# A change to a kernel

A Trainium2 kernel in raw Bass. Each change is traced through the code before it is run; then its result is given, and at the end why.

## The inputs

From the reference program:

~~~python
D_MODEL = 1024
BATCH = 1
SEQ = 1024
DEPTH = 1
ATT_HEADS = 8
HEAD_DIM = 64
D_ATT = ATT_HEADS * HEAD_DIM
Q_BLOCK = 128
ATT_SCALE = HEAD_DIM ** -0.5
FORGET_BIAS_MEAN = 2.0
D_CONV = 256
CONV_WIDTH = 31
POOL_WINDOWS = (2, 4, 8, 16)
N_POOL = len(POOL_WINDOWS)
POOL_GROUP = 64
D_POOL = N_POOL * POOL_GROUP
D_MIX = D_ATT + D_CONV + D_POOL
D_IN = 3 * D_ATT + ATT_HEADS + 2 * D_CONV + D_POOL
D_FF = 2816
FFN_CONV_WIDTH = 3
EPS = 1e-6
NEG = -1e30
DA_HEADS = 4
DA_QK = DA_HEADS * 2 * HEAD_DIM
DA_V = DA_HEADS * 2 * HEAD_DIM
NA_HEADS = 8
NA_W = NA_HEADS * HEAD_DIM
GRID_W = 64
NA_ROWS = 8
NA_COLS = 16
D_FF_2 = int(math.ceil(8 * D_MODEL / 3 / 256) * 256)
IN_COLS = 2 * DA_QK + DA_V + 3 * NA_W + 2 * D_MODEL
NEG_2 = -1e30
_drawn_inputs = setup_inputs
def setup_inputs(seed=0):
    out = dict(first_inputs(seed))
    for name, value in second_inputs(seed + 1).items():
        if name != "x":
            out[name + "_2"] = value
    return out
def setup_inputs(seed=0):
    import zlib
    import numpy as np
    out = dict(_drawn_inputs(seed))
    spreads = {}
    factors = {'norm1_g': 2.802,
     'q_norm_g': 8.0,
     'k_norm_g': 8.0,
     'conv_ln_g': 12.213,
     'conv_ln_b': 11.513,
     'norm2_g': 3.092,
     'lambda_q1_2': 8.0,
     'subln_w_2': 23.155,
     'rpb_2': 25.915,
     'post_mix_w_2': 19.899,
     'pre_ffn_w_2': 13.922,
     'post_ffn_w_2': 27.422,
     'conv_dw_b': 4.28}
    for name, (base, spread) in spreads.items():
        noise = np.random.default_rng([zlib.crc32(name.encode()), seed]).standard_normal(out[name].shape)
        drawn = base * np.exp(spread * noise) if base else spread * noise
        out[name] = __import__('jax').numpy.asarray(drawn.astype(out[name].dtype))
    for name, factor in factors.items():
        out[name] = (out[name] * factor).astype(out[name].dtype)
    return out
~~~

## The kernel

This version passes the check below. Parts that the changes do not touch are left out, as marked.

~~~python
from collections import namedtuple
from contextlib import ExitStack
import numpy as np
import concourse.bass as bass
from concourse import mybir
F32 = mybir.dt.float32
F32R = mybir.dt.float32r
ALU = mybir.AluOpType
ACT = mybir.ActivationFunctionType
P = 128
NTOK = 1024
NT = 8
EPS = 1e-6
NEG = -1e30
NFF = 22
# ... lines 16 to 27 left out
C_ID, C_MASK, C_ONE, C_BLK, C_INV, C_EPS, C_IW, C_SEL = 0, 128, 256, 384, 386, 418, 419, 424
NCST = 432
HALF = [slice(0, 512), slice(512, 1024)]
# ... lines 31 to 44 left out
def weight_tiles():
# ... lines 46 to 60 left out
    t += [("wa", n, 512) for n in range(NT)]
    t += [("wb", n, 512) for n in range(NT)]
# ... lines 63 to 70 left out
TILE = {(name, key): s for s, (name, key, _) in enumerate(TILES)}
# ... lines 72 to 76 left out
    for s, (name, key, _) in enumerate(TILES):
# ... lines 78 to 88 left out
EVENTS = gemm_events()
GEM = {ev: n + 1 for n, ev in enumerate(EVENTS)}
GEM_END = [max(n for (s, _), n in GEM.items() if s == t) for t in range(len(TILES))]
LOW = {}
def low_engines():
    count = {"d": 0, "p": 0}
    g0, wb0 = TILE["w2in", ("g", 0)], TILE["wb", 0]
# ... lines 96 to 98 left out
        LOW[s] = (on, count[on])
low_engines()
SEMAPHORES = """
    aev apo bev bh bl bqs brc brn brv brw bsph bspl bsq bst bvt cc cuc cum dcst dcum dev dg0 dg1 dinv dld0 dld1
    dld2 dld3 dnck0 dnck1 dpl0 dpl1 dqs0 dqs1 dsp0 dsp1 dsp2 dsp3 dstk0 dstk1 dstk2 dsum dtab0 dtab1 dum dx2
# ... lines 104 to 111 stand in the diff
    def __init__(self, queue, ins):
        self.queue, self.ins = queue, ins
    def then_inc(self, sem, n=1):
        self.ins.then_inc(sem, n)
        self.queue.counted(sem, n)
class Queue:
    def __init__(self, e):
        self.e, self.met, self.count, self.own = e, {}, {}, None
    def wait_ge(self, sem, n):
        if n > 0 and self.met.get(id(sem), 0) < n:
            self.met[id(sem)] = n
            self.e.wait_ge(sem, n)
# ... lines 124 to 129 left out
    def act(self, out, in_, func, **kw):
        return Issued(self, self.e.activation(out, in_, func, **kw))
    def tt(self, out, a, b, op):
        return Issued(self, self.e.tensor_tensor(out, a, b, op))
    def stt(self, out, a, s, b, op0, op1):
        return Issued(self, self.e.scalar_tensor_tensor(out=out, in0=a, scalar=s, in1=b, op0=op0, op1=op1))
    def ts(self, out, a, s1, s2, op0, op1=None):
        if s2 is None:
            return Issued(self, self.e.tensor_scalar(out, a, s1, None, op0))
        return Issued(self, self.e.tensor_scalar(out, a, s1, s2, op0, op1))
    def negmax(self, out, a, b, low, scale=1.0):
        return Issued(self, self.e.tensor_tensor_reduce(out=out, in0=a, in1=b, scale=-scale, scalar=3.0e38, op0=ALU.add,
                                                        op1=ALU.min, accum_out=low))
    def dot(self, out, a, b, total):
        return Issued(self, self.e.tensor_tensor_reduce(out=out, in0=a, in1=b, scale=1.0, scalar=0.0, op0=ALU.mult,
# ... lines 145 to 157 left out
    def dma(self, out, in_):
        out, in_ = [x.bitcast(F32) if x.dtype == F32R else x for x in (out, in_)]
        return Issued(self, self.e.dma_start(out, in_))
class Area:
    def __init__(self, nc, lo, hi):
        self.nc, self.lo, self.at, self.hi = nc, lo, lo, hi
    def get(self, name, shape, dt=F32):
        size = int(np.prod(shape[1:])) * 4
        Area.made += 1
        t = self.nc.alloc_sbuf_tensor_at(f"{name}_{Area.made}", list(shape), dt, offset=self.at)
# ... lines 168 to 171 left out
class Program:
    def __init__(self, nc, io, ctx):
        self.nc, self.io, self.S = nc, io, Sems(*[ctx.enter_context(nc.semaphore("s_" + n)) for n in SEMAPHORES])
        full = Area(nc, BASE, TOP)
        self.vec = full.get("vec", [P, NVEC])
        self.cst = full.get("cst", [P, NCST])
# ... lines 178 to 183 left out
        self.wh = full.get("wh", [P, 2, 1024], F32R)
# ... lines 185 to 189 left out
        self.ident = self.cst[:, C_ID:C_ID + 128]
        self.ones = self.cst[:, C_ONE:C_ONE + 128]
        self.epsc = self.cst[:, C_EPS:C_EPS + 1]
        self.blk = self.cst[:, C_BLK:C_BLK + 2]
# ... lines 194 to 206 left out
        self.scolN = small[:, 16:32]
# ... lines 208 to 228 left out
        w.at = mark
# ... lines 230 to 234 left out
        w.at = nacc_end + 7 * 4096
# ... lines 236 to 238 left out
        w.at = mark
# ... lines 240 to 258 left out
        w.at = mark
        self.cv1 = [w.get("cv", [P, NTOK]) for _ in range(2)]
        w.at = fmark
# ... lines 262 to 269 left out
        w.at = gap_lo + 26 * 1024
# ... lines 271 to 278 left out
        self.gt = [gap.get("gt", [P, NTOK]) for _ in range(2)]
        last = Area(nc, tab_lo, TOP)
        mid = Area(nc, va_lo, pt_hi)
        self.tabS = [last.get("tabS", [P, 1664]), mid.get("tabS", [P, 1664])]
        self.mcN = last.get("mc", [P, 128], F32R)
# ... lines 284 to 289 stand in the diff
        self.XT = [mid.get("XT", [P, 512]) for _ in range(4)]
        self.sqh = mid.get("sqh", [P, 512])
        self.YSN = [mid.get("YS", [P, NTOK]) for _ in range(2)]
        self.RBN = mid.get("RBc", [P, NTOK])
        a, b, c = self.stk2
        self.qk3 = [(c[0], c[1]), (a[1], a[2]), (b[0], b[1])]
        self.km3 = [(c[2], a[0]), (b[2], qm1)]
# ... lines 297 to 300 left out
        w.at = lo + 76 * 1024
        self.ga = [w.get("ga", [P, NTOK]) for _ in range(8)]
        w.at = mark
# ... lines 304 to 307 left out
        self.sqT = [self.sq3[0][:, c] for c in HALF]
        late = [Area(nc, at, at + 4096).get("wt", [P, 1024], F32R) for at in (w.at - 12288, w.at - 4096)]
        w.at = lo + 4096
# ... lines 311 to 314 left out
        places = [(late[0][:, :], late[1][:, :])] + [(self.UH2[:, i, :], self.UL2[:, i, :]) for i in (4, 5)]
        places.append((self.wh[:, LAST8 % 2, :], self.wl[:, LAST8 % 2, :]))
        self.wlast = [(h[:, c], l[:, c]) for h, l in places for c in HALF]
# ... lines 318 to 323 left out
    def w_load(self, q, s):
        name, key, w = TILES[s]
        if s >= 2:
            q.wait_ge(self.S.wlP if LOW[s - 2][0] == "p" else self.S.wlD, LOW[s - 2][1])
# ... lines 328 to 333 left out
    def w_halves(self, s):
        if s >= LAST8:
            return self.wlast[s - LAST8]
        return self.wh[:, s % 2, 0:TILES[s][2]], self.wl[:, s % 2, 0:TILES[s][2]]
    def w_freed(self, q, s):
        if s >= LAST8:
            q.wait_ge(self.S.gem, GEM_END[TILE["down2", (3, 7)] if s < LAST8 + 6 else LAST8 - 2])
        elif s >= 2:
            q.wait_ge(self.S.gem, GEM_END[s - 2])
    def w_high(self, q, s):
        w = TILES[s][2]
        q.wait_ge(self.S.raw0 if s % 2 == 0 else self.S.raw1, 16 * (s // 2 + 1))
        self.w_freed(q, s)
        q.act(self.w_halves(s)[0], self.raw[:, s % 2, 0:w], ACT.Copy).then_inc(self.S.wh)
    def w_low(self, q, s):
        w = TILES[s][2]
        h, l = self.w_halves(s)
        q.wait_ge(self.S.wh, s + 1)
        q.tt(l, self.raw[:, s % 2, 0:w], f32(h), ALU.subtract).then_inc(self.S.wlP if LOW[s][0] == "p" else self.S.wlD)
    def w_ready(self, q, s):
        q.wait_ge(self.S.wlP if LOW[s][0] == "p" else self.S.wlD, LOW[s][1])
        return self.w_halves(s)
    def half_product(self, q, s, hi, lo, nk, half, b, m=P, ready=None, ks=None, first=True, last=True, aside=None):
        h, l = self.w_ready(q, s)
        out, c = self.bank(b)[0:m, :], HALF[half]
        ks = list(range(nk)) if ks is None else ks
# ... lines 360 to 368 left out
        if last:
            t.then_inc(self.S.gem)
            assert q.count[id(self.S.gem)] == GEM[s, half if (s, half) in GEM else 0]
    def product(self, q, s, hi, lo, nk, pr, m=P, ready=None, ks=None, aside=None):
        for half in range(2):
            self.half_product(q, s, hi, lo, nk, half, 2 * pr + half, m, ready, ks, True, True, aside)
# ... lines 375 to 378 left out
    def norm_sqrt(self, q, n, w):
        q.wait_ge(self.S.nst, n)
        q.wait_ge(self.S.nrc, n - 1)
        q.act(self.scol[:, 0:w], self.bank(7)[:, 0:w], ACT.Sqrt, bias=self.epsc, scale=1.0 / 1024).then_inc(self.S.nsq)
# ... lines 383 to 385 left out
    def norm_rows(self, q, n, col, t0, t1):
        q.wait_ge(self.S.nrc, n)
        for t in range(t0, t1):
            i = q.mm(self.pair(2)[:, t * 128:t * 128 + 128], col[:, t - t0:t - t0 + 1].to_broadcast([P, P]), self.ident,
# ... lines 390 to 418 left out
    def turned(self, b, w):
# ... lines 420 to 423 left out
    def turned_copy(self, q, pt, n, c, w, q0, tail):
        q.wait_ge(self.S.tr, n + 1)
        q.wait_ge(self.S.pv, tail)
        out = pt[:, c:c + w, q0:q0 + 128]
        if n % 2 == 0:
            q.act(out, self.turned(4, w), ACT.Copy).then_inc(self.S.pta)
        else:
            q.copy(out, self.turned(5, w)).then_inc(self.S.ptd)
    def value_part(self, q, sweep, kc, acts, b0, free, s, between=None):
        h, l = self.w_ready(q, s)
        for t in range(4):
# ... lines 435 to 448 left out
            if kc == 3 or t == 3:
                i.then_inc(self.S.gem)
# ... lines 451 to 467 left out
    def a_done(self, q, name):
        q.wait_ge(self.S.gem, GEM[self.a_tile(name), 1])
    def pe_a(self, q):
        S = self.S
        q.wait_ge(S.dcst, 32)
        def win(name, m=P, n=None):
# ... lines 474 to 479 left out
            self.product(q, self.a_tile(name), self.Ah, self.Al, 8, self.a_pair(name), m, lambda k: q.wait_ge(S.xl, k + 1),
# ... lines 481 to 510 left out
        q.wait_ge(S.xacc, 7)
# ... lines 512 to 537 left out
        for kc in range(4):
            if kc == 1:
                q.wait_ge(S.tap, 62)
                q.wait_ge(S.vt, 4)
# ... lines 542 to 574 left out
    def act_a(self, q):
        S = self.S
        q.wait_ge(S.dcst, 32)
        q.act(self.idR[:, :], self.ident, ACT.Copy).then_inc(S.idr)
        q.act(self.maskR[:, :], self.cst[:, C_MASK:C_MASK + 128], ACT.Copy).then_inc(S.idr)
        for k in range(NT):
            x = self.xin[k % 3][:, :]
            q.wait_ge(self.dld(k % 3), 16 * (k // 3 + 1))
            q.act(self.Ah[k], x, ACT.Copy, scale=self.V("g1", k)).then_inc(S.xh)
            if k == 0:
                self.w_high(q, 0)
                q.act(self.acc1[:, :], x, ACT.Square).then_inc(S.xs)
            else:
                q.wait_ge(S.xacc, k - 2)
                q.act(self.sq1[k % 2][:, :], x, ACT.Square).then_inc(S.xs)
        q.wait_ge(S.dsp0, 16)
        q.wait_ge(S.dsp1, 16)
# ... lines 592 to 607 left out
        def scale_root(n):
            q.wait_ge(S.qst, n + 1)
            q.wait_ge(S.qrc, n)
            q.act(self.scol[:, 0:16], self.bank(7)[:, 0:16], ACT.Sqrt, bias=self.epsc, scale=1.0 / 64).then_inc(S.qsqrt)
# ... lines 612 to 617 left out
        def pool_out(n):
            q.wait_ge(S.po, n + 1)
            q.act(self.pout[n][:, :], self.pair(self.a_pair(f"po{n}")), ACT.Copy, scale=self.V("psc", n)).then_inc(S.apo)
        def value(tok):
            s = TILE["wv", (tok // 4, 3)]
            q.wait_ge(S.gem, GEM[s, tok % 4])
            q.wait_ge(S.po, 2)
            q.act(self.V1[:, tok, :, 1:65], self.bank(tok).rearrange("p (h d) -> p h d", d=64), ACT.Copy,
                  scale=self.rc8[:, tok:tok + 1]).then_inc(S.vt)
# ... lines 627 to 638 left out
        q.act(e1, e1, ACT.Exp, scale=-1.0).then_inc(S.fga)
# ... lines 640 to 685 left out
        for j in range(2):
            q.wait_ge(S.lny, j + 1)
            q.act(self.cacc[j][:, :], self.cacc[j][:, :], ACT.Silu, bias=self.V("lnb", j),
                  scale=self.V("lng", j)).then_inc(S.lnc2)
# ... lines 690 to 706 left out
        S = self.S
# ... lines 708 to 866 left out
        S = self.S
# ... lines 868 to 879 left out
        after = {7: [0], 8: [1], 9: [2], 12: [3], 13: [4], 14: [5], 16: [6], 18: [7]}
# ... lines 881 to 892 left out
        S = self.S
# ... lines 894 to 922 left out
        S = self.S
# ... lines 924 to 940 left out
        S = self.S
# ... lines 942 to 946 left out
        S = self.S
# ... lines 948 to 955 left out
        S = self.S
# ... lines 957 to 963 left out
    def max_rows(self, q, h):
        S = self.S
# ... lines 966 to 968 left out
        shape = [64, 8, 128]
        rows = self.bank(4)[64:128, 0:128].unsqueeze(1).to_broadcast(shape)
        sel = self.cst[64:128, C_SEL:C_SEL + 8].unsqueeze(2).to_broadcast(shape)
        q.tt(qm[64:128, :].rearrange("p (b t) -> p b t", t=128), rows, sel, ALU.mult).then_inc(S.qmr)
    def pe_att1(self, q):
        S = self.S
# ... lines 975 to 1013 left out
        S = self.S
# ... lines 1015 to 1042 left out
        S = self.S
# ... lines 1044 to 1077 left out
    def pool_att1(self, q):
        S = self.S
        q.wait_ge(S.gem, GEM_END[TILE["pw", 1]])
        q.memset(f32(self.stk1[2][2][:, :]), 1.0).then_inc(S.kone)
        for h in range(8):
            a = 64 * (h % 2)
            row = 64 - h % 2
# ... lines 1085 to 1097 left out
        S = self.S
# ... lines 1099 to 1123 left out
        S = self.S
# ... lines 1125 to 1139 left out
        S = self.S
# ... lines 1141 to 1158 left out
        S = self.S
# ... lines 1160 to 1178 left out
        S = self.S
# ... lines 1180 to 1184 left out
        S = self.S
# ... lines 1186 to 1195 left out
        part, i = step
# ... lines 1197 to 1207 left out
        S = self.S
# ... lines 1209 to 1240 left out
    def act_ff1(self, q):
        S = self.S
        def evac(x):
# ... lines 1244 to 1254 left out
            elif part == "v":
                q.wait_ge(S.uev, 2 * i + 2)
                q.wait_ge(S.ul, i)
                q.act(self.cv1[1][:, :], self.ub[1][:, 2:2 + NTOK], ACT.Copy,
                      scale=self.V("fdw", 3 * (NFF + i) + 2)).then_inc(S.ucv)
# ... lines 1260 to 1289 left out
        S = self.S
# ... lines 1291 to 1346 left out
        S = self.S
# ... lines 1348 to 1362 left out
        S = self.S
# ... lines 1364 to 1372 left out
        for part in range(2):
# ... lines 1374 to 1388 left out
    def act_proj2(self, q):
        S = self.S
# ... lines 1391 to 1401 left out
        for tag, sweep, kc in self.SWEEPS2:
            s = TILE["w2v", (tag, sweep, kc)]
            self.w_high(q, s + 1)
            for t in range(4 if kc == 3 else 0):
# ... lines 1406 to 1409 left out
                sc = self.rc8[:, tok:tok + 1]
                if tag == "b":
                    q.act(self.VB[:, tok, :, 1:65], self.bank(tok).rearrange("p (h d) -> p h d", d=64), ACT.Copy,
                          scale=sc).then_inc(S.bvt)
# ... lines 1414 to 1417 left out
    def dve_proj2(self, q):
        S = self.S
        for n, key in enumerate(self.PROJ2):
# ... lines 1421 to 1428 left out
            scale = {"qa": 0.125 * 4.0 ** key[1], "qb": 0.125}
# ... lines 1430 to 1438 left out
        at = VEC["lam"][0]
# ... lines 1440 to 1450 left out
        S = self.S
# ... lines 1452 to 1458 left out
        S = self.S
# ... lines 1460 to 1471 left out
    def gate_steps(self, q, u, k0, k1):
        S = self.S
        n, half = u // 2, u % 2
# ... lines 1475 to 1483 left out
        if k1 == 8:
            i.then_inc(S.gem)
            assert q.count[id(S.gem)] == GEM[s, half]
    def pe_att2(self, q):
        S = self.S
        def score(u):
            h, i = u // 8, u % 8
            for c in range(2):
# ... lines 1492 to 1495 left out
                self.scores(q, self.stk2[g % 3], i * 128, 0, NTOK, c).then_inc(S.sc)
# ... lines 1497 to 1501 left out
        def value(w):
# ... lines 1503 to 1505 left out
            q.wait_ge(S.ya, w)
# ... lines 1507 to 1509 left out
            m.then_inc(S.pv)
# ... lines 1511 to 1521 left out
    def act_att2(self, q):
        S = self.S
        def exps(u):
            for c in range(2):
# ... lines 1526 to 1529 left out
                q.act(p, p, ACT.Exp, bias=m[:, 0:1], scale=-1.0, accum_out=total).then_inc(S.ex)
        def copied(w):
            q.wait_ge(S.pv, w + 1)
            q.wait_ge(S.dqs0, 256)
            q.wait_ge(S.dqs1, 256)
            q.wait_ge((S.dya0, S.dya1)[w % 2], 16 * (w // 2))
            q.act(self.y2[w % 2][:, :], self.bank(6)[:, 0:256], ACT.Copy).then_inc(S.ya)
        def copies(u):
            self.turned_copy(q, self.PT2, self.CN2 + 2 * u, 0, 4, u % 2 * 128, u // 2)
        def gate_half(u):
            n, half = u // 2, u % 2
            q.wait_ge(S.gem, GEM[TILE["w2in", ("g", n)], half])
            q.wait_ge(S.dqs1, 256)
            q.wait_ge((S.dg0, S.dg1)[n % 2], 16 * (n // 2))
            q.act(self.gt[n % 2][:, HALF[half]], self.bank(7), ACT.Copy).then_inc(S.gtc)
# ... lines 1545 to 1563 left out
    def dve_att2(self, q):
        S = self.S
        def maxes(u):
            h, i = u // 8, u % 8
            for c in range(2):
                j = u % 2 * 2 + c
                m, at = self.mxc[:, 4 * j:4 * j + 4], 896 - 128 * i
                q.wait_ge(S.sc, 64 + 2 * u + c + 1)
# ... lines 1572 to 1603 left out
    def pool_att2(self, q):
        S = self.S
        for u in range(32):
# ... lines 1607 to 1612 left out
            q.tt(gt[:, HALF[half]], gt[:, HALF[half]], self.RB[:, HALF[half]], ALU.mult).then_inc(S.gtm)
# ... lines 1614 to 1616 left out
            if u == 26:
                q.wait_ge(S.sc, 112)
                q.memset(f32(self.km3[0][0][:, :]), 1.0).then_inc(S.kone)
        q.wait_ge(S.sc, 128)
        q.memset(f32(self.km3[1][0][:, :]), 1.0).then_inc(S.kone)
    def sp_att2(self, q):
        S = self.S
        def y_store(w):
            q.wait_ge(S.ya, w + 1)
            cols = slice(256 * (w % 4), 256 * (w % 4) + 256)
            q.dma(self.io["s_ya"][w // 4, :, cols], self.y2[w % 2][:, :]).then_inc((S.dya0, S.dya1)[w % 2], 16)
        for u in range(32):
            h, i = (u + 1) // 8, (u + 1) % 8
            if i == 7:
                q.wait_ge(S.dqs0, 256)
                q.wait_ge(S.dqs1, 256)
                for c in range(2):
                    g = 2 * h + c + 3
                    q.wait_ge(S.sc, 64 + 2 * (u + 1) + c + 1)
# ... lines 1636 to 1668 left out
        at = []
# ... lines 1670 to 1675 left out
    def na_qk(self, q, h):
        S = self.S
        q.wait_ge(S.dqs0, 256)
        q.wait_ge(S.dqs1, 256)
        q.wait_ge(S.sc, (112, 127, 128)[min(h, 2)])
        if h > 2:
            q.wait_ge(S.tsc, 64 + 12 * (h - 2))
# ... lines 1683 to 1689 left out
        S = self.S
        q.wait_ge((S.dstk0, S.dstk1, S.dstk2)[h % 3], (576, 576, 384)[h % 3] + 96 * (h // 3) + (64 if part == 1 else 96))
    def na_km(self, q, h):
        S = self.S
        self.na_loaded(q, h, 1)
        q.wait_ge(S.kone, 4 + min(h, 1))
        q.wait_ge(S.sc, 128)
        if h == 1:
            q.wait_ge(S.pv, 16)
        if h > 1:
            q.wait_ge(S.tsc, 64 + 12 * (h - 1))
        (kl, qm), sem, (t, r) = self.km3[h % 2], (S.dstk0, S.dstk1, S.dstk2)[h % 3], (h // 2, 64 * (h % 2))
# ... lines 1702 to 1705 left out
        S = self.S
        q.wait_ge((S.dtab0, S.dtab1)[h % 2], (16 if h % 2 == 0 else 0) + 32 * (h // 2) + 16 * part)
    def na_tab(self, q, h):
        S = self.S
        q.wait_ge(S.mx, 128 + 8 * (h - 1) if h > 1 else 128)
        if h == 1:
            q.wait_ge(S.pv, 16)
# ... lines 1713 to 1716 left out
        S = self.S
# ... lines 1718 to 1725 left out
    def na_behind(n):
        g, r = n // 6, n % 6
        unit = n + 4 if n < 12 else 4 * g + 8 + r if r < 4 and g < 14 else None
        halved = {4: 1, 8: 2, 12: 3}[n] if n in (4, 8, 12) else g + 2 if r == 4 and 2 <= g < 14 else None
        turned = {4: 1, 9: 2, 12: 3}[n] if n in (4, 9, 12) else g + 2 if r == 5 and 2 <= g < 14 else None
        rows = {5: 1, 10: 2, 13: 3}[n] if n in (5, 10, 13) else g + 1 if r == 1 and 3 <= g < 15 else None
        return unit, halved, turned, rows
    def na_turned(self, g):
        return self.bank((4, 5, 4, 4)[g] if g < 4 else 4 + (g + 1) % 2)
    def wa_out(self, a):
        return self.bank(2 if a == 14 else 3)
    def pe_na(self, q):
        S = self.S
        places = self.branch_places()
        def unit(u):
# ... lines 1741 to 1745 left out
            if u >= 4:
                q.wait_ge(S.gtc, 32)
                q.wait_ge(S.ya, 16)
# ... lines 1749 to 1753 left out
            i.then_inc(S.sc)
        def rows(g):
            q.wait_ge(S.mhl, 18 + 2 * g + 2)
            q.wait_ge(S.mx, 128 + 4 * g + 4)
            self.turned_wait(q, self.CN2 + 62)
            self.turned_wait(q, self.CN2 + 63)
            q.wait_ge(S.qmr, 8 + g)
            q.wait_ge(S.tyc, 8 + (g - 2 if g >= 4 else 1 if g > 1 else 0))
            q.transpose(self.na_turned(g)[:, 0:128], f32(self.mcN[:, :]), self.ident).then_inc(S.mtr)
        def step(n):
            h, c, kb, cols, _ = self.na_step(n)
            (qt, kh), (kl, qm) = self.qk3[h % 3], self.km3[h % 2]
            self.na_loaded(q, h, 2)
            q.wait_ge(S.qmr, 8 + 2 * h + c + 1)
# ... lines 1768 to 1773 left out
            q.mm(out, kl[:, ks], qm[:, at], False, True).then_inc(S.tsc)
        def value(n):
# ... lines 1776 to 1780 left out
            q.wait_ge(S.vone, 2)
            q.wait_ge(S.qmr, 8 + (g + 1 if g < 2 else min(g + 2, 16)))
            q.wait_ge(S.tyc, 8 + g - 1)
            q.mm(self.bank(4 + g % 2)[:, cols], v[:, at:at + 128], self.XT[n % 4][:, cols], n % 6 == 0,
                 n % 6 == 5).then_inc(S.tpv)
        def branch(place):
            for part, a, b in places[place]:
# ... lines 1788 to 1795 left out
                if part == "rows":
                    q.wait_ge(S.brc, a + 1)
                    q.wait_ge(S.brn, 2 * a + b)
                    for t in range(4):
                        c = 48 + 8 * a + 4 * b + t
                        i = q.mm(self.bank(3)[:, t * 128:t * 128 + 128], self.rcols[:, c:c + 1].to_broadcast([P, P]),
                                 self.ident, True, True)
                    i.then_inc(S.brw)
                if part == "wa":
                    n, half, k = a // 2, a % 2, b
                    s = TILE["wa", n]
# ... lines 1807 to 1813 stand in the diff
                    q.mm(out, h[:, ws], self.Ah[k][:, HALF[half]], k == 0, False)
                    q.mm(out, h[:, ws], self.Al[k][:, HALF[half]], False, False)
                    i = q.mm(out, l[:, ws], self.Ah[k][:, HALF[half]], False, k == 3)
                    if k == 3:
                        i.then_inc(S.gem)
                        assert q.count[id(S.gem)] == GEM[s, half]
# ... lines 1820 to 1823 left out
        rows(0)
        for n in range(99):
            u, _, g, _ = self.na_behind(n)
            if n < 96:
                step(n)
                if u is not None:
# ... lines 1830 to 1833 left out
            if n < 96:
                branch(2 * n + 1)
                if g is not None:
                    rows(g)
        branch(192)
    def act_na(self, q):
        S = self.S
        places = self.branch_places()
# ... lines 1842 to 1845 left out
        def taken(g):
            h, c = g // 2, g % 2
            q.wait_ge(S.tpv, 64 + 6 * g + 6)
            q.wait_ge(S.pv, 16)
            q.wait_ge(S.dg1, 128)
            q.wait_ge(S.yn, 8 + h - 1)
            q.wait_ge(S.dsum, 32 * (8 + h) - 48)
            q.act(self.YSN[h % 2][:, HALF[c]], self.bank(4 + c), ACT.Copy).then_inc(S.tyc)
        def high(tl):
            q.wait_ge(S.yn, 8 + 2 * tl + 2)
            q.act(self.Ah[4 + tl], self.RBN[:, :], ACT.Copy).then_inc(S.mxh)
        def branch(place):
            for part, a, b in places[place]:
                yb = self.yba[a % 2]
                if part == "square":
                    q.wait_ge((S.dsp0, S.dsp1)[a % 2], 32 + 16 * (a // 2))
                    q.wait_ge(S.dg0, 128)
                    q.wait_ge(S.bst, 2 * a + b)
                    q.act(self.sqh[:, :], yb[:, HALF[b]], ACT.Square).then_inc(S.bsq)
                if part == "root":
                    q.wait_ge(S.brv, a + 1)
                    q.wait_ge(S.brc, a)
                    q.act(self.sd, self.e2, ACT.Sqrt).then_inc(S.bqs)
                if part == "split":
                    q.wait_ge(S.brn, 2 * a + 2)
# ... lines 1871 to 1888 stand in the diff
        places = self.branch_places()
        def unit(u):
            h, j = u // 8, u % 8
            _, nb, c0 = self.na_geo(j)
            q.wait_ge(S.sc, 128 + u + 1)
# ... lines 1894 to 1898 left out
        def halves(g):
            c, at = 4 * (g % 2), 8 * (g // 2 % 2) + 4 * (g % 2)
            m = self.mlowN[:, at:at + 4]
            q.wait_ge(S.mx, 128 + 4 * g + 4)
            q.wait_ge(S.mhl, 18 + 2 * g)
            q.wait_ge(S.mtr, 8 + g)
# ... lines 1905 to 1921 stand in the diff
            self.na_tabled(q, h, 2)
            q.wait_ge(S.tpv, 64 + n - 3)
            q.wait_ge(S.dya0, 128)
            q.wait_ge(S.dya1, 128)
            q.wait_ge(S.dg0, 128)
# ... lines 1927 to 1929 left out
        def inverse(h):
            q.wait_ge(S.dsum, 32 * (8 + h) + 32)
            q.wait_ge(S.dinv, 32 * (8 + h) - 16)
            q.recip(self.scolN[:, 8:16], self.scolN[:, 0:8]).then_inc(S.yrc)
        def share(h):
            a = 64 * (h % 2)
            q.wait_ge(S.dinv, 32 * (8 + h) + 32)
            q.wait_ge(S.tyc, 8 + 2 * h + 2)
            y = self.RBN[a:a + 64, :]
            q.tt(y, self.YSN[h % 2][a:a + 64, :], y, ALU.mult).then_inc(S.yn)
# ... lines 1940 to 1950 stand in the diff
                if part == "root":
                    q.wait_ge(S.bst, 2 * a + 2)
                    s0 = self.s0[:, 8 * a:8 * a + 8]
                    q.wait_own()
                    q.stt(self.e2, s0, EPS, s0, ALU.mult, ALU.mult).then_inc(S.step)
# ... lines 1956 to 1959 left out
                    q.recip(self.rcols[:, 48 + 8 * a:56 + 8 * a], self.sd).then_inc(S.brc)
                if part == "rows":
                    q.wait_ge(S.brw, 2 * a + b + 1)
                    yh = yb[:, HALF[b]]
                    q.stt(yh, yh, self.lt[:, 6:7], self.bank(3), ALU.mult, ALU.mult).then_inc(S.brn)
# ... lines 1965 to 1987 stand in the diff
            if n >= 30 and n % 12 == 6:
                share((n - 30) // 12)
# ... lines 1990 to 2041 stand in the diff
        def y_load(h):
            q.wait_ge(S.dya0, 32 * (h + 1))
            q.wait_ge(S.dya1, 32 * (h + 1))
            q.wait_ge(S.gtm, 32)
            q.wait_ge(S.pv, 16)
            q.wait_ge(S.bspl, h - 1)
            q.dma(self.yba[h % 2][:, :], self.io["s_ya"][h, :, :]).then_inc((S.dsp0, S.dsp1)[h % 2], 16)
        def g_load(v):
            n, half = v // 2, v % 2
            q.wait_ge((S.dg0, S.dg1)[n % 2], 128)
            q.wait_ge(S.bspl, 4)
            q.wait_ge((S.dyw0, S.dyw1)[half], 16 * n)
            q.dma(self.gab[half], self.io["s_g"][n, :, HALF[half]]).then_inc((S.dsp0, S.dsp1)[half], 16)
        def branch(place):
            for part, a, b in places[place]:
# ... lines 2057 to 2062 left out
                if part == "wa":
                    n, half, k = a // 2, a % 2, b
                    if half == 0 and k == 2:
                        self.w_load(q, TILE["wa", n] + 3)
# ... lines 2067 to 2086 left out
    def load8(self, i):
        S = self.S
        return (S.dld0, S.dld1, S.dld2, S.dld3, S.dsp0, S.dsp1, S.dsp2, S.dsp3)[i], self.LD[i]
    def pe_wb(self, q):
        S = self.S
        s = TILE["wb", 0]
        def piece(n, half, ks, first, last):
            self.half_product(q, s + n, self.Ah[4:8], self.Al[4:8], 4, half, 2 * n + half, P,
# ... lines 2095 to 2101 stand in the diff
            for half in range(2):
                piece(n, half, ([3], [2, 3])[n], False, True)
        for n in range(2, NT):
            q.wait_ge(S.wbe, n - 1)
            self.product(q, s + n, self.Ah[4:8], self.Al[4:8], 4, n % 2)
    def act_wb(self, q):
        S = self.S
        def mixed(n):
# ... lines 2110 to 2117 stand in the diff
        S = self.S
        def mixed(n):
            q.wait_ge(S.wbh, n + 1)
            q.tt(self.ML[:, n, :], self.ga[2 * (n % 4)][:, :], f32(self.MH[:, n, :]), ALU.subtract).then_inc(S.wbl)
# ... lines 2122 to 2128 stand in the diff
            q.tt(b, self.pair(n % 2), b, ALU.mult).then_inc(S.wbe)
            if n == 7:
                sem, base = self.load8(i)
                q.wait_ge(sem, base + 32)
                q.wait_ge(S.wba, 7)
                q.wait_own()
                q.tt(a, a, b, ALU.add).then_inc(S.wba)
# ... lines 2136 to 2138 left out
    def pool_wb(self, q):
        S = self.S
        for n in range(7):
            i = n % 4
            sem, base = self.load8(i)
            q.wait_ge(S.wbe, n + 1)
            q.wait_ge(sem, base + 16 * (n // 4 + 1))
            q.tt(self.ga[2 * i][:, :], self.ga[2 * i][:, :], self.ga[2 * i + 1][:, :], ALU.add).then_inc(S.wba)
    def sp_wb(self, q):
        S = self.S
        def load(n):
# ... lines 2150 to 2152 left out
            q.wait_ge(S.wsm, 16)
            q.wait_ge(S.dinv, 32 * 16)
            q.wait_ge(S.dyw0, 16 * (n + 1))
            q.wait_ge(S.dyw1, 16 * (n + 1))
            q.wait_ge(S.wbl, n - 3)
            q.dma(self.ga[2 * i][:, :], self.io["s_yaw"][n, :, :]).then_inc(self.load8(i)[0], 16)
# ... lines 2159 to 2162 left out
        for n in range(NT):
            self.w_load(q, TILE["wb", n] + 3)
            if n + 3 < NT:
                load(n + 3)
    def pe_out2(self, q):
        S = self.S
# ... lines 2169 to 2184 left out
        for half in range(2):
            for n in range(NT):
                x = 8 * half + n
                q.wait_ge(S.wbe, 8)
                q.wait_ge(S.ps, 8 + x - 3)
                self.half_product(q, TILE["w2out", (half, n)], mh, ml, 8, half, (x + 1) % 4, P,
                                  lambda k: q.wait_ge(S.wbl, k + 1), None, True, True, norm4)
        q.wait_ge(S.ps, 24)
        self.half_product(q, g0, self.Ah, self.Al, 8, 0, 0, P, lambda k: q.wait_ge(S.x3l, k + 1), None, True, True, stats5)
        self.half_product(q, u0, self.Ah, self.Al, 8, 0, 2, P, None, None, True, True, rows5)
        for k in range(8):
            for s, b in ((g0, 1), (u0, 3)):
                self.half_product(q, s, self.Ah, self.Al, 8, 1, b, P, lambda k: q.wait_ge(S.x3l, 9 + k), [k], k == 0, k == 7)
    def act_out2(self, q):
        S = self.S
        def rows(half):
            q.wait_ge(S.nrow, 4 + half)
            q.act(self.RB2[:, HALF[half]], self.bank(4 + half), ACT.Copy).then_inc(S.nrb)
        def x3(n, half):
            c = HALF[half]
            q.wait_ge(S.x3a, 8 * half + n + 1)
            q.act(self.Ah[n][:, c], self.YA[:, n, c], ACT.Copy, scale=self.V("preff", n)).then_inc(S.x3h)
            if n == 0:
                q.wait_ge(S.nst, 4 + half)
                q.act(self.acc3[:, c], self.YA[:, n, c], ACT.Square).then_inc(S.xs)
            else:
                q.wait_ge(S.xacc, 7 + 7 * half + n - 2)
                q.act(self.sq3[n % 2][:, c], self.YA[:, n, c], ACT.Square).then_inc(S.xs)
        for half in range(2):
            c = HALF[half]
            for n in range(NT):
# ... lines 2216 to 2218 left out
                self.w_high(q, s + 1)
                if x == 8:
                    self.norm_sqrt(q, 4, 4)
                if x == 9:
                    rows(0)
                q.wait_ge(S.gem, GEM[s, 0])
                q.wait_ge(S.wbl, 8)
                q.act(self.YA[:, n, c], b, ACT.Copy, scale=self.V("post", n)).then_inc(S.wya)
# ... lines 2227 to 2240 left out
    def dve_out2(self, q):
        S = self.S
        def mult(n, half):
            c = HALF[half]
            q.wait_ge(S.nrb, 4 + half)
            q.wait_ge(S.wya, 8 * half + n + 1)
            q.tt(self.YA[:, n, c], self.YA[:, n, c], self.RB2[:, c], ALU.mult).then_inc(S.x3m)
        def add(n, half):
# ... lines 2249 to 2251 left out
            q.wait_ge(S.x3m, 8 * half + n + 1)
            q.tt(y, y, f32(self.Al[n])[:, HALF[half]], ALU.add).then_inc(S.x3a)
        def low(n, half):
            c = HALF[half]
            q.wait_ge(S.x3h, 8 * half + n + 1)
            q.stt(self.Al[n][:, c], self.YA[:, n, c], self.V("preff", n), f32(self.Ah[n])[:, c], ALU.mult,
                  ALU.subtract).then_inc(S.x3l)
        def total(half):
            c = HALF[half]
            q.wait_ge(S.xs, 16 + 8 * half)
            q.wait_ge(S.xacc, 13 + 7 * half)
            q.tt(self.acc3[:, c], self.acc3[:, c], self.sq3[1][:, c], ALU.add).then_inc(S.xacc)
        for half in range(2):
# ... lines 2265 to 2299 left out
    def pool_out2(self, q):
        S = self.S
        def total(n, half):
            c = HALF[half]
            q.wait_ge(S.xs, 8 + 8 * half + n + 1)
            q.wait_ge(S.xacc, 7 + 7 * half + n - 1)
            q.tt(self.acc3[:, c], self.acc3[:, c], self.sq3[n % 2][:, c], ALU.add).then_inc(S.xacc)
        for half in range(2):
# ... lines 2308 to 2318 left out
        S = self.S
        return (S.dstk0, S.dstk1, S.dtab0, S.dtab1)[n % 4], (864, 864, 144, 128)[n % 4]
    def sp_out2(self, q):
        S = self.S
        def x3(n, half):
            sem, _ = self.x3_sem(n)
            q.wait_ge(S.x3a, 8 * half + n + 1)
            q.dma(self.io["s_x3"][n, :, HALF[half]], self.YA[:, n, HALF[half]]).then_inc(sem, 16)
        q.wait_ge(S.gem, GEM_END[TILE["wb", 7]])
# ... lines 2328 to 2330 left out
        for half in range(2):
# ... lines 2332 to 2349 left out
    def f2_evac(self, q, x):
        S = self.S
        ups = sum(isinstance(p, str) for p, _ in self.STEPS2[:x + 1])
        part, i = self.STEPS2[x]
        if isinstance(part, str):
            q.wait_ge(S.uev, 44 + ups)
# ... lines 2356 to 2364 left out
    def pe_ff2(self, q):
        S = self.S
        def norm(half, k):
            if (half, k) == (0, 5):
                q.wait_ge(S.xacc, 21)
# ... lines 2370 to 2374 left out
        for x, step in enumerate(self.STEPS2):
# ... lines 2376 to 2386 left out
            else:
                j0, j1 = CH[i]
                hi, lo = self.u2(j0, j1)
                self.product(q, s, hi, lo, j1 - j0, x % 2, P, lambda k: q.wait_ge(S.ul, 22 + j0 + k + 1))
        hi, lo = self.u2(*CH[4])
        def piece(x, ks):
# ... lines 2393 to 2395 left out
            q.wait_ge(S.uev, 87 if x == 0 else 88)
            q.wait_ge(S.fad, x - 3)
            for k in ks:
                ws = slice(k * P, k * P + P)
                q.wait_ge(S.ul, 41 + k if k < 3 else 44 if g == 0 else 45)
# ... lines 2401 to 2403 left out
            if k == 3:
                t.then_inc(S.gem)
# ... lines 2406 to 2409 left out
        def rows(g):
            q.wait_ge(S.nrc, 7 + g)
            for t in range((GROUPS[g].stop - GROUPS[g].start) // P):
                i = q.mm(self.bank(4 + g)[:, t * P:t * P + P], self.last_col(g)[:, t:t + 1].to_broadcast([P, P]), self.ident,
                         True, True)
            i.then_inc(S.nrow)
# ... lines 2416 to 2429 left out
    def act_ff2(self, q):
        S = self.S
        def evac(x):
            part, i = self.STEPS2[x]
            if part == "g":
                q.wait_ge(S.uev, 44 + 2 * i + 1)
                q.act(self.cv2[i % 2][:, :], self.cv2[i % 2][:, :], ACT.Silu).then_inc(S.usl)
            elif part == "u":
                q.wait_ge(S.umul, 22 + i + 1)
                self.u_slot_free(q, i, "down2", 0)
                q.act(self.UH2[:, i % NU, :], self.cv2[2][:, :], ACT.Copy).then_inc(S.uh)
            elif i == 0:
                n = part[1]
                q.wait_ge(S.gem, GEM[self.f2_tile(self.STEPS2[x]), 1])
# ... lines 2444 to 2471 left out
        for half, c in enumerate(HALF):
# ... lines 2473 to 2483 left out
        S = self.S
# ... lines 2485 to 2538 left out
        for half, c in enumerate(HALF):
# ... lines 2540 to 2546 left out
        for half, c in enumerate(HALF):
# ... lines 2548 to 2577 left out
        S = self.S
# ... lines 2579 to 2600 left out
        S = self.S
# ... lines 2602 to 2624 left out
        for part in (self.pe_a, self.pe_att1, self.pe_out1, self.pe_ff1, self.pe_proj2, self.pe_att2, self.pe_na,
                     self.pe_wb, self.pe_out2, self.pe_ff2):
            part(q)
    def act(self, e):
        q = Queue(e)
        for part in (self.act_a, self.act_att1, self.act_out1, self.act_ff1, self.act_proj2, self.act_att2, self.act_na,
                     self.act_wb, self.act_out2, self.act_ff2):
            part(q)
    def dve(self, e):
        q = Queue(e)
        for part in (self.dve_a, self.dve_att1, self.dve_out1, self.dve_ff1, self.dve_proj2, self.dve_att2, self.dve_na,
                     self.dve_wb, self.dve_out2, self.dve_ff2):
# ... lines 2637 to 2639 left out
        for part in (self.pool_a, self.pool_att1, self.pool_out1, self.pool_ff1, self.pool_proj2, self.pool_att2, self.pool_na,
                     self.pool_wb, self.pool_out2, self.pool_ff2):
# ... lines 2642 to 2644 left out
        for part in (self.sp_a, self.sp_att1, self.sp_out1, self.sp_ff1, self.sp_proj2, self.sp_att2, self.sp_na,
                     self.sp_wb, self.sp_out2, self.sp_ff2):
            part(q)
def build(nc, aps, out):
    io = dict(aps)
    io["out"] = out
    def scratch(name, shape, dt=F32):
        return nc.dram_tensor(name, list(shape), dt, kind="Internal").ap()
# ... lines 2653 to 2688 left out
        self.ap, self.at = ap, at
# ... lines 2690 to 2696 left out
        at, lst = {}, []
# ... lines 2698 to 2736 left out
    for t, at in (("qa", 0), ("ka", 512), ("qb", 1536), ("kb", 2048)):
# ... lines 2738 to 2749 left out
        at, k = VEC[name]
# ... lines 2751 to 2798 left out
    for half in range(2):
# ... lines 2800 to 2823 left out
~~~

## The check

Each version is built for the chip and then run in the instruction-level simulator with its race detector on. The run must end, and the outputs must be finite and agree with the reference within bounds. A version can fail by a data race, a semaphore race, a deadlock, NaN or inf, wrong values, a read of memory that it has not written, or a refusal by the build. The simulator fills memory that was never written with NaN and refuses most reads of bytes that still belong to an earlier tile.

## Change 1, to the kernel above

~~~diff
--- before.py
+++ after.py
@@ -104,8 +104,8 @@
     dya0 dya1 dyw0 dyw1 ex fad fga fgz fmu foD foP fuh fy g2a g2s gem gh gl gtc gtm gts hlh hll hp idr kone lae
     lam lnc2 lnm lnq lnrc lnrow lnsq lnst lnt lny mhl mtr mx mxh mxl nm nrb nrc nrow nsq nst pa ph pl po ps pt
     pta ptd pv pwh pwl pwo qmr qn qrc qrow qsq qsqrt qst raw0 raw1 sc sig step tad tap tex tpv tr tsc tyc ucn
-    ucv uev uh ul umul usl vone vt wba wbe wbh wbl wev wh wlD wlP wsm wya x3a x3h x3l x3m xacc xh xl xs ya yn
-    yrc
+    ucv uev uh ul umul usl vone vt wac wba wbe wbh wbl wev wh wlD wlP wsm wya x3a x3h x3l x3m xacc xh xl xs ya
+    yn yrc
 """.split()
 Sems = namedtuple("Sems", SEMAPHORES)
 class Issued:
@@ -284,6 +284,7 @@
         yb = mid.get("yb", [P, NTOK])
         self.yba = [Area(nc, lo, lo + 4096).get("yb", [P, NTOK]), yb]
         self.gab = [yb[:, 0:512], yb[:, 512:1024]]
+        self.yaw = [self.yba[0][:, c] for c in HALF]
         qm1 = mid.get("stk", [P, NTOK], F32R)
         mid.at = gap_lo
         self.tabT = [mid.get("tabT", [P, 1536]) for _ in range(2)]
@@ -1807,7 +1808,7 @@
                     h, l = self.w_ready(q, s)
                     q.wait_ge(S.brn, 8)
                     q.wait_ge(S.bspl, k + 1)
-                    q.wait_ge(S.wsm, a - (a == 14))
+                    q.wait_ge(S.wac, a - (a == 14))
                     if a == 14:
                         q.wait_ge(S.tad, 96)
                     ws, out = slice(k * P, k * P + P), self.wa_out(a)
@@ -1871,18 +1872,43 @@
                     q.act(self.Ah[a], yb[:, :], ACT.Copy).then_inc(S.bsph)
                 if part == "wa" and a % 2 == 0 and b == 2:
                     self.w_high(q, TILE["wa", a // 2] + 1)
+        def copied(place):
+            for part, a, b in places[place]:
+                if part == "wa" and b == 3:
+                    q.wait_ge(S.gem, GEM[TILE["wa", a // 2], a % 2])
+                    q.wait_ge(S.bspl, 4)
+                    q.wait_ge(S.wsm, a - 1)
+                    q.act(self.yaw[a % 2], self.wa_out(a), ACT.Copy).then_inc(S.wac)
+        def rows(g):
+            h, c = g // 2, g % 2
+            q.wait_ge(S.mtr, 8 + g + 1)
+            q.wait_ge(S.sc, 128)
+            q.wait_ge(S.pv, 16)
+            q.wait_ge(S.tsc, 64 + 12 * (h - 1) if h > 1 else 0)
+            for b in range(4):
+                at = 512 * c + 128 * b
+                i = q.act(self.km3[h % 2][1][64:128, at:at + 128], self.na_turned(g)[64:128, 0:128], ACT.Copy,
+                          scale=self.cst[64:128, C_SEL + 4 * c + b:C_SEL + 4 * c + b + 1])
+            i.then_inc(S.qmr)
         q.wait_ge(S.gem, GEM_END[TILE["w2in", ("g", 15)]])
+        rows(0)
         for n in range(99):
             if n < 96:
                 branch(2 * n)
                 exps(n)
+                copied(2 * n)
+                if self.na_behind(n)[3] is not None:
+                    rows(self.na_behind(n)[3])
             if n >= 8 and n % 6 == 2:
                 taken((n - 8) // 6)
             if n < 96:
                 branch(2 * n + 1)
+                copied(2 * n + 1)
             if n >= 43 and n % 24 == 19:
                 high((n - 43) // 24)
         branch(192)
+        copied(192)
+        self.w_high(q, TILE["wb", 1])
         high(3)
     def dve_na(self, q):
         S = self.S
@@ -1905,17 +1931,6 @@
             q.copy(self.mcN[:, 64 + c:68 + c], m).then_inc(S.mhl)
             q.wait_own()
             q.tt(self.mcN[:, 96 + c:100 + c], m, f32(self.mcN[:, 64 + c:68 + c]), ALU.subtract).then_inc(S.mhl)
-        def rows(g):
-            h, c = g // 2, g % 2
-            q.wait_ge(S.mtr, 8 + g + 1)
-            q.wait_ge(S.sc, 128)
-            q.wait_ge(S.pv, 16)
-            q.wait_ge(S.tsc, 64 + 12 * (h - 1) if h > 1 else 0)
-            shape = [64, 4, 128]
-            turned = self.na_turned(g)[64:128, 0:128].unsqueeze(1).to_broadcast(shape)
-            sel = self.cst[64:128, C_SEL + 4 * c:C_SEL + 4 * c + 4].unsqueeze(2).to_broadcast(shape)
-            q.tt(self.km3[h % 2][1][64:128, HALF[c]].rearrange("p (b t) -> p b t", t=128), turned, sel,
-                 ALU.mult).then_inc(S.qmr)
         def add(n):
             h, _, _, cols, t0 = self.na_step(n)
             q.wait_ge(S.tsc, 64 + n + 1)
@@ -1940,11 +1955,6 @@
         def mixed(tl):
             q.wait_ge(S.mxh, 9 + tl)
             q.tt(self.Al[4 + tl], self.RBN[:, :], f32(self.Ah[4 + tl]), ALU.subtract).then_inc(S.mxl)
-        def product(a):
-            n, half = a // 2, a % 2
-            q.wait_ge(S.gem, GEM[TILE["wa", n], half])
-            q.wait_ge((S.dsp0, S.dsp1)[half], 48 + 16 * (n + 1))
-            q.tt(self.gab[half], self.wa_out(a), self.gab[half], ALU.mult).then_inc(S.wsm)
         def branch(place):
             for part, a, b in places[place]:
                 yb = self.yba[a % 2]
@@ -1965,23 +1975,18 @@
                 if part == "split":
                     q.wait_ge(S.bsph, a + 1)
                     q.tt(self.Al[a], yb[:, :], f32(self.Ah[a]), ALU.subtract).then_inc(S.bspl)
-                if part == "wa" and b == 3:
-                    product(a)
         q.wait_ge(S.mx, 128)
         q.memset(f32(self.mcN[:, :]), 0.0).then_inc(S.mhl)
         for u in range(4):
             unit(u)
         halves(0)
-        rows(0)
         for n in range(96):
-            u, halved, _, g = self.na_behind(n)
+            u, halved, _, _ = self.na_behind(n)
             add(n)
             if u is not None:
                 unit(u)
             if halved is not None:
                 halves(halved)
-            if g is not None:
-                rows(g)
             branch(2 * n)
             if n >= 22 and n % 12 == 10:
                 inverse((n - 22) // 12)
@@ -1990,52 +1995,67 @@
             if n >= 44 and n % 24 == 20:
                 mixed((n - 44) // 24)
             branch(2 * n + 1)
-        product(13)
         self.w_low(q, TILE["wb", 0])
         share(6)
         inverse(7)
-        product(14)
-        product(15)
         share(7)
+        self.w_low(q, TILE["wb", 1])
         mixed(3)
     def pool_na(self, q):
         S = self.S
         places = self.branch_places()
-        def sums(h):
+        def sums(h, part):
             row = 64 - h % 2
-            q.wait_ge(S.tyc, 8 + 2 * h + 2)
-            q.wait_ge(S.yrc, 8 + h)
-            q.dma(self.io["s_sum"][h:h + 1, :], self.YSN[h % 2][row:row + 1, :]).then_inc(S.dsum, 16)
-            q.wait_ge(S.dsum, 32 * (8 + h) + 16)
-            q.dma(self.scolN[:, 0:8], self.io["s_sum"][h:h + 1, :].rearrange("o (p c) -> (o p) c", c=8)).then_inc(S.dsum, 16)
-        def inverses(h):
+            if part == 0:
+                q.wait_ge(S.tyc, 8 + 2 * h + 2)
+                q.wait_ge(S.yrc, 8 + h)
+                q.dma(self.io["s_sum"][h:h + 1, :], self.YSN[h % 2][row:row + 1, :]).then_inc(S.dsum, 16)
+            else:
+                q.wait_ge(S.dsum, 32 * (8 + h) + 16)
+                q.dma(self.scolN[:, 0:8], self.io["s_sum"][h:h + 1, :].rearrange("o (p c) -> (o p) c", c=8)).then_inc(
+                    S.dsum, 16)
+        def inverses(h, part):
             a = 64 * (h % 2)
-            q.wait_ge(S.yrc, 8 + h + 1)
-            q.wait_ge(S.dinv, 32 * (8 + h))
-            q.dma(self.io["s_inv"][h:h + 1, :].rearrange("o (p c) -> (o p) c", c=8), self.scolN[:, 8:16]).then_inc(S.dinv, 16)
-            q.wait_ge(S.dinv, 32 * (8 + h) + 16)
-            q.wait_ge(S.mxl, 8 + h // 2)
-            q.wait_ge(S.pv, 16)
-            q.dma(self.RBN[a:a + 64, :], self.io["s_inv"][h:h + 1, :].to_broadcast([64, NTOK])).then_inc(S.dinv, 16)
+            if part == 0:
+                q.wait_ge(S.yrc, 8 + h + 1)
+                q.wait_ge(S.dinv, 32 * (8 + h))
+                q.dma(self.io["s_inv"][h:h + 1, :].rearrange("o (p c) -> (o p) c", c=8), self.scolN[:, 8:16]).then_inc(
+                    S.dinv, 16)
+            else:
+                q.wait_ge(S.dinv, 32 * (8 + h) + 16)
+                q.wait_ge(S.mxl, 8 + h // 2)
+                q.wait_ge(S.pv, 16)
+                q.dma(self.RBN[a:a + 64, :], self.io["s_inv"][h:h + 1, :].to_broadcast([64, NTOK])).then_inc(S.dinv, 16)
+        def product(a):
+            n, half = a // 2, a % 2
+            q.wait_ge(S.wac, a + 1)
+            q.wait_ge((S.dsp0, S.dsp1)[half], 48 + 16 * (n + 1))
+            q.tt(self.gab[half], self.yaw[half], self.gab[half], ALU.mult).then_inc(S.wsm)
+            q.wait_ge(S.wsm, a + 1)
+            q.dma(self.io["s_yaw"][n, :, HALF[half]], self.gab[half]).then_inc((S.dyw0, S.dyw1)[half], 16)
         def branch(place):
             for part, a, b in places[place]:
                 if part == "wa":
                     n, half, k = a // 2, a % 2, b
                     if half == 0 and k == 2 and n < 7:
                         self.w_low(q, TILE["wa", n] + 1)
-                    if k == 3:
-                        q.wait_ge(S.wsm, a + 1)
-                        q.dma(self.io["s_yaw"][n, :, HALF[half]], self.gab[half]).then_inc((S.dyw0, S.dyw1)[half], 16)
+                    if k == 3 and a < 13:
+                        product(a)
         for n in range(96):
             branch(2 * n)
-            if n >= 15 and n % 12 == 3:
-                sums((n - 15) // 12)
-            if n >= 23 and n % 12 == 11:
-                inverses((n - 23) // 12)
+            if n >= 15 and n % 12 in (3, 5):
+                sums((n - 15) // 12, n % 12 // 5)
+            if n >= 23 and n % 12 in (11, 1):
+                inverses((n - 23) // 12, n % 12 % 11)
             branch(2 * n + 1)
-        sums(7)
-        inverses(7)
+        sums(7, 0)
         branch(192)
+        product(13)
+        sums(7, 1)
+        product(14)
+        inverses(7, 0)
+        inverses(7, 1)
+        product(15)
     def sp_na(self, q):
         S = self.S
         places = self.branch_places()
@@ -2095,7 +2115,7 @@
                               lambda k: q.wait_ge(S.mxl, 9 + k), ks, first, last)
         q.wait_ge(S.tad, 96)
         for n in range(2):
-            q.wait_ge(S.wsm, 16 * n)
+            q.wait_ge(S.wac, 16 * n)
             for half in range(2):
                 piece(n, half, ([0, 1, 2], [0, 1])[n], True, False)
         for n in range(2):
@@ -2110,8 +2130,8 @@
             q.wait_ge(S.wba, n + 1)
             q.act(self.MH[:, n, :], self.ga[2 * (n % 4)][:, :], ACT.Copy).then_inc(S.wbh)
         for n in range(NT):
-            self.w_high(q, TILE["wb", n] + 1)
             if n:
+                self.w_high(q, TILE["wb", n] + 1)
                 mixed(n - 1)
         mixed(7)
     def dve_wb(self, q):
@@ -2122,7 +2142,8 @@
         for n in range(NT):
             i = n % 4
             a, b = self.ga[2 * i][:, :], self.ga[2 * i + 1][:, :]
-            self.w_low(q, TILE["wb", n] + 1)
+            if n:
+                self.w_low(q, TILE["wb", n] + 1)
             sem, base = self.load8(4 + i)
             q.wait_ge(S.gem, GEM[TILE["wb", n], 1])
             q.wait_ge(sem, base + 16 * (n // 4 + 1))
~~~

### Trace

1. Hunks in order.
- SEMAPHORES gains `wac`.
- `self.yaw` names the two 512-column halves of `yba[0]` (4 KiB at `lo`).
- `pe_na`, part "wa": the wait on `wsm` becomes `wac`, same numbers, guarding banks 3 and 2 (a = 14).
- `act_na`: new `copied` (bank 2/3 to `yaw`, increments `wac`). New `rows` on the Scalar queue (bank 4/5 to `km3[h%2][1][64:128]`, four activations, one `qmr`). `w_high(wb 1)` placed before `high(3)`.
- `dve_na`: `rows` and `product` removed; `w_low(wb 1)` added before `mixed(3)`.
- `pool_na`: `sums` and `inverses` split into part 0 and part 1 at different n. `product` now on Pool, from SBUF `yaw` and `gab`, followed by the store to `s_yaw`.
- `pe_wb`: `wsm` 16n becomes `wac` 16n.
- `act_wb`, `dve_wb`: the n = 0 weight split is dropped, having moved earlier.

2. `wac` against banks. Does PE overwrite a bank before it is copied? For a = 1, PE waits `wac` >= 1, and `copied` has then read bank 3 for a = 0. For a = 14 it waits 13 and writes bank 2, while bank 3 holds a = 13. For a = 15 it waits 15, so a = 13 has been copied out of bank 3 and a = 14 out of bank 2. In `pe_wb`, n = 1 waits 16 before banks 2 and 3. The line `q.wait_ge(S.wac, a - (a == 14))` closes this.

3. `yaw` bytes. Is `yba[0]` still in use? `copied` waits `bspl` 4, after all four `yb` splits. It also waits `wsm` a - 1, so product a - 2, the last reader of the same half, is done. For a = 13 that is 12, products 0 to 11. Pool reads only after `wac` a + 1, from SBUF, which that engine may access. Placement of other tiles near `lo` is partly left out; nothing printed conflicts.

4. `rows` on ACT. The operands are legal: PSUM input, SBUF output, a [64,1] scale from `cst`, all on partitions 64 to 127. For g = 0, columns 0..511 take `C_SEL + 0..3`; for g = 1, columns 512..1023 take `C_SEL + 4..7`. This matches the removed broadcast product. Only the last activation carries `qmr`. The Trainium skill calls ScalarE's queue strict FIFO, and its PSUM page says engine-attached updates fire on completion; it does not state completion order between two ACTIVATEs, so this stays a small doubt. The waits `mtr`, `sc`, `pv`, `tsc` moved along.

5. Queue position of ACT `rows(g)`: it stands before ACT `branch(2n+1)`, while PE's transpose stands after PE's `branch(2n+1)`. If that PE place needed an ACT part of the same place, both would block. `branch_places` is left out, so this cannot be settled.

6. Weight split of `wb 1`. `w_high` waits `gem` for `wa 7`, whose last half needs `wac` 15, met inside `copied(192)` just before. `w_low` on DVE follows `w_low(wb 0)`, so the `wlD` order is kept. `act_wb` and `dve_wb` skip n = 0 symmetrically. No count is doubled.

7. `sums` schedule: `if n >= 15 and n % 12 in (3, 5)`, h = (n - 15)//12, part = n % 12 // 5.
- n = 15: h = 0, part 0. n = 17: h = 0, part 1.
- n = 51: h = 3, part 0. n = 53: h = 3, part 1.
- n = 87: h = 6, part 0. n = 89: h = 6, part 1.

After the loop come `sums(7, 0)` and `sums(7, 1)`. All eight heads get both parts.

8. `inverses` schedule: `if n >= 23 and n % 12 in (11, 1)`, h = (n - 23)//12, part = n % 12 % 11.
- n = 23: h = 0, part 0. n = 25: h = 0, part 1.
- n = 59: h = 3, part 0. n = 61: h = 3, part 1.
- n = 83: h = 5, part 0. n = 85: h = 5, part 1.
- n = 95: h = 6, part 0. Part 1 of h = 6 falls at n = 97.

The loop is `for n in range(96)`, so n = 97 never comes. Does the tail issue it? The tail holds `sums(7, 0)`, `branch(192)`, `product(13)`, `sums(7, 1)`, `product(14)`, `inverses(7, 0)`, `inverses(7, 1)`, `product(15)`. There is no `inverses(6, 1)`. The old code did both DMAs of h = 6 at n = 95.

9. Who waits for it? `dinv` enters at 256 (the h = 0 wait is 32 * 8). Heads 0 to 5 bring it to 448, and `inverses(6, 0)` to 464. DVE's in-loop `share` runs at n = 30 to 90, h = 0 to 5, so `share(6)` stands after the loop, before `inverse(7)`. It waits `q.wait_ge(S.dinv, 32 * (8 + h) + 32)` = 480. Sixteen are missing.

10. Could another increment supply them? The next on `dinv` is `inverses(7, 0)` on Pool. It first waits `yrc` >= 16, which only `inverse(7)` on DVE gives, and that is queued behind `share(6)`. It also waits `dinv` >= 480 itself. So DVE waits for Pool and Pool for DVE. `product(15)`, behind Pool's blocked wait, never runs, `wsm` stays at 15, and `sp_wb` load waits 16 for ever.

11. Is anything reached sooner? Products 13 and 14 need `wac` 14 and 15 from ACT, with `wsm` 12 and 13 behind them; these are met without DVE's tail past `w_low(wb 0)`. `RBN` rows 0..63 would have lacked head 6's inverse, but no instruction reads them, because the wait holds.

12. Weighing. The missing `inverses(6, 1)` stops DVE and Pool on every schedule. The `qmr` on the last of four activations and the ACT/PE place order are only possible troubles; the second would also be a hang. The forecast is a deadlock, at `share(6)` waiting for `dinv` 480.

Verdict before the run: it deadlocks (chance of passing: 2 in 100).

### Result

The version deadlocked.

~~~text
DeadlockException: Deadlock detected!
simulate(): machine quiescent with 41 timeline(s) still parked — deadlock:
  core 0 I-17768: parked on SemWait { wait: SyncWait { sync_type: semaphore, id: 241, ant_name: Some("s_wlD"), wait_mode: sem_ge_imm, wait_value: Some(127), wait_reg: None }, receive_overhead_ns: 29 }
  core 0 I-17786:
~~~

## Trying a fix

Steps 8 to 10 found it: `inverses(6, 1)` is never issued. The printed wait, `s_wlD` 127, is likely for `wb` 1, whose `w_low` stands behind `share(6)`; the message is cut before naming `dinv` 480. `sums` loses no part. Pool's tail must issue the call before `inverses(7, 0)`.

~~~diff
--- before.py
+++ after.py
@@ -2049,4 +2049,5 @@
                 inverses((n - 23) // 12, n % 12 % 11)
             branch(2 * n + 1)
+        inverses(6, 1)
         sums(7, 0)
         branch(192)
~~~

The added call takes `dinv` from 464 to 480, so `share(6)`, `inverse(7)` and the rest of the tail can proceed. Its own waits are met earlier: 464 by `inverses(6, 0)`, `mxl` 11 by `mixed(2)` at n = 92. No count is doubled, since n = 97 never comes. The single `qmr` on four activations and the reuse of `yba[0]` could still hide a race, a smaller risk. Chance of passing: 84 in 100.

The patched version passed the check.

The run confirms that the missing call was the fault: `inverses(6, 1)` lets the program end with correct outputs in the simulator; it was not run on a chip. The patch cures the fault and keeps the whole change. The call's own waits also hold what follows them in Pool's queue. By the printed waits the call could stand anywhere in Pool's tail before `inverses(7, 0)`. The reading of the printed wait as `wb` 1 rests on left-out numbering, so the try calls it only likely.

## Why change 1 failed

The deciding rule is the code's own semaphore arithmetic: a wait for a count that only a later, blocked instruction could complete is never met. Before the change, one call of `inverses` issued both DMAs of a head at the same n, so the loop's last trip finished head 6.

A chip would be harmed too (not run): the Trainium skill's page on debugging hangs names unsatisfiable semaphore waits as a cause of hangs.

The trace in hindsight. The forecast was right, and steps 8 to 10 decided it; their counts hold. Step 12 named the wait at `share(6)`, which the printed part of the message does not show; the wait that it prints lies further down the chain if it is for `wb` 1. Step 5 called the Scalar and Tensor place order unsettled, but the printed `na_behind` settles it: for g >= 1 its third value places Tensor's transpose one or two trips before the fourth places Scalar's `rows(g)`, so the two never share a trip. Step 4 left open the single `qmr` on the fourth activation; the patched version keeps it, so the simulator accepts it, which settles nothing about a chip. Step 6 leaned on left-out lines for the `wlD` order and for what place 192 holds, and step 3 partly for the neighbours of `yaw`.

To carry over. When a block that ran once per head is split into parts at different loop trips, compute the trip of every part for the last heads, and check that any part past the loop's end is issued in the tail, ahead in its own queue of every wait that needs its count, whether directly or through other queues.
